# Modulation-row matmuls of the head loop spread over the attention-score hooks, with a new PSUM home and moved loads, stores and evacuation

A Trainium2 kernel in raw Bass, reviewed for correctness before it was run.

## The reference

~~~python
import math
import jax
import jax.numpy as jnp
from jax import lax
import numpy as np
D_MODEL = 1024
BATCH = 1
SEQ = 512
DEPTH = 1
DEC_BATCH = 1
DEC_SEQ = 32
PAST_LEN = 512
CHUNK = 64
HEAD_DIM = 64
N_HEADS = D_MODEL // HEAD_DIM
N_KV_HEADS = 4
GROUP = N_HEADS // N_KV_HEADS
WINDOW = 128
N_BUCKETS = 32
MAX_DISTANCE = 128
CONV_WIDTH = 3
D_CONV = D_MODEL
N_GROUPS = 8
EXPERTS_PER_GROUP = 8
N_EXPERTS = N_GROUPS * EXPERTS_PER_GROUP
TOP_K_IN_GROUP = 2
D_EXPERT = 512
EXPERT_BLOCK = 128
RMS_EPS = 1e-6
Q_COLS = N_HEADS * HEAD_DIM
KV_COLS = N_KV_HEADS * HEAD_DIM
COL_SIZES = (Q_COLS, KV_COLS, KV_COLS, D_CONV, D_CONV, D_CONV, D_MODEL, D_MODEL)
SPLIT_POINTS = tuple(int(v) for v in np.cumsum(COL_SIZES)[:-1])
IN_COLS = sum(COL_SIZES)
kernel_name = "hybrid_swa_shortconv_hiermoe_stream_step"
def rmsnorm(x, w):
    x32 = x.astype(jnp.float32)
    y = x32 * lax.rsqrt(jnp.mean(x32 * x32, axis=-1, keepdims=True) + RMS_EPS)
    return (y * w.astype(jnp.float32)).astype(x.dtype)
def t5_bucket(rel):
    half = N_BUCKETS // 2
    max_exact = half // 2
    n = jnp.abs(rel)
    far = max_exact + (jnp.log(jnp.maximum(n, 1).astype(jnp.float32) / max_exact)
                       / math.log(MAX_DISTANCE / max_exact) * (half - max_exact)).astype(jnp.int32)
    far = jnp.minimum(far, half - 1)
    return jnp.where(rel > 0, half, 0) + jnp.where(n < max_exact, n, far)
def window_sink_attention(q, k_all, v_all, n_past, past_valid, rel_bias, attn_sinks):
    bsz, t = q.shape[0], q.shape[1]
    cq = min(t, CHUNK)
    nc = t // cq
    n_keys = n_past + cq
    idx = jnp.arange(nc)[:, None] * cq + jnp.arange(n_keys)[None, :]
    kb = k_all[:, idx].astype(jnp.float32)
    vb = v_all[:, idx].astype(jnp.float32)
    valid = idx >= (0 if past_valid else n_past)
    rel = jnp.arange(n_keys)[None, :] - n_past - jnp.arange(cq)[:, None]
    bias = rel_bias.astype(jnp.float32)[t5_bucket(rel)]
    bias = jnp.transpose(bias, (2, 0, 1)).reshape(N_KV_HEADS, GROUP, cq, n_keys)
    qb = q.reshape(bsz, nc, cq, N_KV_HEADS, GROUP, HEAD_DIM).astype(jnp.float32)
    s = jnp.einsum("bnqkgd,bnskd->bnkgqs", qb, kb) * (HEAD_DIM ** -0.5) + bias
    s = jnp.where(valid[None, :, None, None, None, :], s, -jnp.inf)
    sink = attn_sinks.astype(jnp.float32).reshape(N_KV_HEADS, GROUP)[None, None, :, :, None, None]
    m = jnp.maximum(jnp.max(s, axis=-1, keepdims=True), sink)
    p = jnp.exp(s - m)
    den = jnp.sum(p, axis=-1, keepdims=True) + jnp.exp(sink - m)
    o = jnp.einsum("bnkgqs,bnskd->bnqkgd", p / den, vb)
    return o.reshape(bsz, t, N_HEADS * HEAD_DIM).astype(q.dtype)
def token_mixer(h, k_past, v_past, conv_past, past_valid, rel_bias, w_in, q_norm_w, k_norm_w,
                attn_sinks, conv_w, w_out):
    bsz, t, _ = h.shape
    n_past = k_past.shape[1]
    proj = h @ w_in
    q, k, v, b_g, c_g, u_in, g_a, g_c = jnp.split(proj, SPLIT_POINTS, axis=-1)
    q = rmsnorm(q.reshape(bsz, t, N_HEADS, HEAD_DIM), q_norm_w)
    k = rmsnorm(k.reshape(bsz, t, N_KV_HEADS, HEAD_DIM), k_norm_w)
    v = v.reshape(bsz, t, N_KV_HEADS, HEAD_DIM)
    k_all = jnp.concatenate([k_past, k], axis=1)
    v_all = jnp.concatenate([v_past, v], axis=1)
    attn = window_sink_attention(q, k_all, v_all, n_past, past_valid, rel_bias, attn_sinks)
    u_all = jnp.concatenate([conv_past, c_g * u_in], axis=1)
    conv = conv_w[0] * u_all[:, 0:t]
    for i in range(1, CONV_WIDTH):
        conv = conv + conv_w[i] * u_all[:, i:i + t]
    merged = jax.nn.sigmoid(g_a) * attn + jax.nn.sigmoid(g_c) * (b_g * conv)
    return (merged @ w_out, k_all[:, -n_past:], v_all[:, -n_past:], u_all[:, -(CONV_WIDTH - 1):])
def hierarchical_moe(h, w_router_group, b_router_group, w_router_expert, b_router_expert,
                     w_gate, w_up, w_down):
    lead = h.shape[:-1]
    hf = h.reshape(-1, D_MODEL)
    n = hf.shape[0]
    h32 = hf.astype(jnp.float32)
    g_prob = jax.nn.softmax(h32 @ w_router_group.astype(jnp.float32)
                            + b_router_group.astype(jnp.float32), axis=-1)
    g_w, g_idx = lax.top_k(g_prob, 1)
    e_logits = (jnp.einsum("nd,gde->nge", h32, w_router_expert.astype(jnp.float32))
                + b_router_expert.astype(jnp.float32))
    e_logits = jnp.take_along_axis(e_logits, g_idx[:, :, None], axis=1)[:, 0]
    e_w, e_idx = lax.top_k(jax.nn.softmax(e_logits, axis=-1), TOP_K_IN_GROUP)
    e_w = e_w / jnp.sum(e_w, axis=-1, keepdims=True)
    expert_id = g_idx * EXPERTS_PER_GROUP + e_idx
    combine_w = g_w * e_w
    n_assign = n * TOP_K_IN_GROUP
    flat_e = expert_id.reshape(-1)
    flat_tok = jnp.repeat(jnp.arange(n, dtype=jnp.int32), TOP_K_IN_GROUP)
    flat_w = combine_w.reshape(-1)
    order = jnp.argsort(flat_e)
    sorted_e = flat_e[order]
    counts = jnp.bincount(flat_e, length=N_EXPERTS)
    starts = jnp.cumsum(counts) - counts
    padded = (counts + EXPERT_BLOCK - 1) // EXPERT_BLOCK * EXPERT_BLOCK
    ends = jnp.cumsum(padded)
    dest = (ends - padded)[sorted_e] + jnp.arange(n_assign) - starts[sorted_e]
    n_rows = -(-n_assign // EXPERT_BLOCK) * EXPERT_BLOCK + N_EXPERTS * EXPERT_BLOCK
    n_blocks = n_rows // EXPERT_BLOCK
    tok_buf = jnp.full((n_rows,), n, jnp.int32).at[dest].set(flat_tok[order])
    w_buf = jnp.zeros((n_rows,), jnp.float32).at[dest].set(flat_w[order])
    block_e = jnp.minimum(jnp.searchsorted(ends, jnp.arange(n_blocks) * EXPERT_BLOCK, side="right"),
                          N_EXPERTS - 1)
    x_rows = jnp.concatenate([hf, jnp.zeros((1, D_MODEL), hf.dtype)], axis=0)[tok_buf]
    x_rows = x_rows.reshape(n_blocks, EXPERT_BLOCK, D_MODEL)
    def expert_block(args):
        xb, e = args
        return (jax.nn.silu(xb @ w_gate[e]) * (xb @ w_up[e])) @ w_down[e]
    y_rows = lax.map(expert_block, (x_rows, block_e)).reshape(n_rows, D_MODEL)
    y = jnp.zeros((n + 1, D_MODEL), jnp.float32).at[tok_buf].add(
        y_rows.astype(jnp.float32) * w_buf[:, None])
    return y[:n].astype(h.dtype).reshape(lead + (D_MODEL,))
def encoder_layer(x, c, k_past, v_past, conv_past, past_valid, rel_bias, w_ada, b_ada, norm1_w,
                  w_in, q_norm_w, k_norm_w, attn_sinks, conv_w, w_out, norm2_w, w_router_group,
                  b_router_group, w_router_expert, b_router_expert, w_gate, w_up, w_down):
    mod = (jax.nn.silu(c.astype(jnp.float32)) @ w_ada.astype(jnp.float32)
           + b_ada.astype(jnp.float32)).astype(x.dtype)[:, None, :]
    shift1, scale1, gate1, shift2, scale2, gate2 = jnp.split(mod, 6, axis=-1)
    h = rmsnorm(x, norm1_w) * (1 + scale1) + shift1
    mix, k_new, v_new, conv_new = token_mixer(h, k_past, v_past, conv_past, past_valid, rel_bias,
                                              w_in, q_norm_w, k_norm_w, attn_sinks, conv_w, w_out)
    x = x + gate1 * mix
    h = rmsnorm(x, norm2_w) * (1 + scale2) + shift2
    x = x + gate2 * hierarchical_moe(h, w_router_group, b_router_group, w_router_expert,
                                     b_router_expert, w_gate, w_up, w_down)
    return x, k_new, v_new, conv_new
def setup_inputs(seed: int = 0) -> dict:
    key = jax.random.key(seed)
    ks = jax.random.split(key, 26)
    f32 = jnp.float32
    L = DEPTH
    rows = min(WINDOW, PAST_LEN)
    def nrm(k, shape, scale):
        return jax.random.normal(k, shape, f32) * scale
    return {
        "x_prompt": nrm(ks[0], (BATCH, SEQ, D_MODEL), 1.0),
        "x_sample": nrm(ks[1], (DEC_BATCH, DEC_SEQ, D_MODEL), 1.0),
        "state_attn_k": nrm(ks[2], (L, DEC_BATCH, rows, N_KV_HEADS, HEAD_DIM), 1.0),
        "state_attn_v": nrm(ks[3], (L, DEC_BATCH, rows, N_KV_HEADS, HEAD_DIM), 1.0),
        "state_conv": nrm(ks[4], (L, DEC_BATCH, CONV_WIDTH - 1, D_CONV), 1.0),
        "c_prompt": nrm(ks[5], (BATCH, D_MODEL), 1.0),
        "c_sample": nrm(ks[6], (DEC_BATCH, D_MODEL), 1.0),
        "rel_bias": nrm(ks[7], (N_BUCKETS, N_HEADS), 0.5),
        "w_ada": nrm(ks[8], (L, D_MODEL, 6 * D_MODEL), D_MODEL ** -0.5),
        "b_ada": nrm(ks[9], (L, 6 * D_MODEL), 0.02),
        "norm1_w": 1.0 + nrm(ks[10], (L, D_MODEL), 0.05),
        "w_in": nrm(ks[11], (L, D_MODEL, IN_COLS), D_MODEL ** -0.5),
        "q_norm_w": 1.0 + nrm(ks[12], (L, HEAD_DIM), 0.05),
        "k_norm_w": 1.0 + nrm(ks[13], (L, HEAD_DIM), 0.05),
        "attn_sinks": nrm(ks[14], (L, N_HEADS), 1.0),
        "conv_w": nrm(ks[15], (L, CONV_WIDTH, D_CONV), CONV_WIDTH ** -0.5),
        "w_out": nrm(ks[16], (L, D_MODEL, D_MODEL), D_MODEL ** -0.5),
        "norm2_w": 1.0 + nrm(ks[17], (L, D_MODEL), 0.05),
        "w_router_group": nrm(ks[18], (L, D_MODEL, N_GROUPS), D_MODEL ** -0.5),
        "b_router_group": nrm(ks[19], (L, N_GROUPS), 0.01),
        "w_router_expert": nrm(ks[20], (L, N_GROUPS, D_MODEL, EXPERTS_PER_GROUP), D_MODEL ** -0.5),
        "b_router_expert": nrm(ks[21], (L, N_GROUPS, EXPERTS_PER_GROUP), 0.01),
        "w_gate": nrm(ks[22], (L, N_EXPERTS, D_MODEL, D_EXPERT), D_MODEL ** -0.5),
        "w_up": nrm(ks[23], (L, N_EXPERTS, D_MODEL, D_EXPERT), D_MODEL ** -0.5),
        "w_down": nrm(ks[24], (L, N_EXPERTS, D_EXPERT, D_MODEL), D_EXPERT ** -0.5),
    }
def reference(x_prompt, x_sample, state_attn_k, state_attn_v, state_conv, c_prompt, c_sample,
              rel_bias, w_ada, b_ada, norm1_w, w_in, q_norm_w, k_norm_w, attn_sinks, conv_w,
              w_out, norm2_w, w_router_group, b_router_group, w_router_expert, b_router_expert,
              w_gate, w_up, w_down):
    y_prompt, y_sample = x_prompt, x_sample
    bp = x_prompt.shape[0]
    kp, vp, cp, ks, vs, cs = [], [], [], [], [], []
    for l in range(DEPTH):
        zero_kv = jnp.zeros((bp, WINDOW, N_KV_HEADS, HEAD_DIM), x_prompt.dtype)
        zero_conv = jnp.zeros((bp, CONV_WIDTH - 1, D_CONV), x_prompt.dtype)
        y_prompt, k_new, v_new, c_new = encoder_layer(
            y_prompt, c_prompt, zero_kv, zero_kv, zero_conv, False, rel_bias, w_ada[l], b_ada[l],
            norm1_w[l], w_in[l], q_norm_w[l], k_norm_w[l], attn_sinks[l], conv_w[l], w_out[l],
            norm2_w[l], w_router_group[l], b_router_group[l], w_router_expert[l],
            b_router_expert[l], w_gate[l], w_up[l], w_down[l])
        kp.append(k_new)
        vp.append(v_new)
        cp.append(c_new)
        y_sample, k_new, v_new, c_new = encoder_layer(
            y_sample, c_sample, state_attn_k[l], state_attn_v[l], state_conv[l], True, rel_bias,
            w_ada[l], b_ada[l], norm1_w[l], w_in[l], q_norm_w[l], k_norm_w[l], attn_sinks[l],
            conv_w[l], w_out[l], norm2_w[l], w_router_group[l], b_router_group[l],
            w_router_expert[l], b_router_expert[l], w_gate[l], w_up[l], w_down[l])
        ks.append(k_new)
        vs.append(v_new)
        cs.append(c_new)
    new_attn_k_prompt = jnp.stack(kp)
    new_attn_v_prompt = jnp.stack(vp)
    new_conv_prompt = jnp.stack(cp)
    new_attn_k_sample = jnp.stack(ks)
    new_attn_v_sample = jnp.stack(vs)
    new_conv_sample = jnp.stack(cs)
    return (y_prompt, y_sample, new_attn_k_prompt, new_attn_v_prompt, new_conv_prompt,
            new_attn_k_sample, new_attn_v_sample, new_conv_sample)
_drawn_inputs = setup_inputs
def setup_inputs(seed=0):
    import zlib
    import numpy as np
    out = dict(_drawn_inputs(seed))
    spreads = {}
    factors = {'q_norm_w': 8.0, 'attn_sinks': 15.204, 'b_router_group': 8.0, 'b_router_expert': 5.416}
    for name, (base, spread) in spreads.items():
        noise = np.random.default_rng([zlib.crc32(name.encode()), seed]).standard_normal(out[name].shape)
        drawn = base * np.exp(spread * noise) if base else spread * noise
        out[name] = jnp.asarray(drawn.astype(out[name].dtype))
    for name, factor in factors.items():
        out[name] = (out[name] * factor).astype(out[name].dtype)
    return out
~~~

## The kernel before

This version passed the check below.

Parts that the change does not touch are left out, as marked.

~~~python
from contextlib import ExitStack
import concourse.bass as bass
from concourse import mybir
F32 = mybir.dt.float32
F32R = mybir.dt.float32r
BF16 = mybir.dt.bfloat16
F16 = mybir.dt.float16
U32 = mybir.dt.uint32
I32 = mybir.dt.int32
ALU = mybir.AluOpType
ACT = mybir.ActivationFunctionType
AX = mybir.AxisListType
P = 128
D = 1024
KT8 = D // P
SEQ = 512
DEC = 32
WIN = 128
HD = 64
NH = 16
NKV = 4
NG = 8
EPG = 8
NE = NG * EPG
DE = 512
EPS = 1e-6
PAD = 2
NT = PAD + SEQ + PAD + DEC
HALF = NT // 2
SAMP = PAD + SEQ + PAD
TILES = [(PAD + P * t, P, 0) for t in range(SEQ // P)] + [(SAMP, DEC, 1)]
NTT = len(TILES)
NTOK = SEQ + DEC
C_Q, C_K, C_V, C_B = 0, NH * HD, (NH + NKV) * HD, (NH + 2 * NKV) * HD
C_C, C_U, C_GA, C_GC = C_B + D, C_B + 2 * D, C_B + 3 * D, C_B + 4 * D
NJ = D // P
NREL = 384
MASKED = -1.0e30
CAP = 64
FIRST = 1
NSING = NE // 2
NDOUB = 17
NBLK = NSING + NDOUB
NBODY = NSING // 2
OOB = 2048.0
HOLE = 41
NLEAD = 4
ORDER = (0, 1, 4, 2, 3)
O_EXP, O_SING, O_DOUB = 0, NE + NDOUB, NE + NDOUB + NSING + 1
O_SUM = O_DOUB + NDOUB + 1
O_N = O_SUM + 2
# ... lines 52 to 65 left out
def encoder_step(nc, ins, outs):
    g = ins
    y_p, y_s, nk_p, nv_p, ncv_p, nk_s, nv_s, ncv_s = outs
    with ExitStack() as ctx:
        def sb(name, shape, dt=F32):
            return ctx.enter_context(nc.sbuf_tensor(name, shape, dt))
        def rounded(name, places):
            with ExitStack() as inner:
                at, tensors = 0, []
                for i, (off, n) in enumerate(places):
                    if off > at:
                        inner.enter_context(nc.sbuf_tensor(f"{name}_gap{i}", [P, off - at], F32))
                    tensors.append(inner.enter_context(nc.sbuf_tensor(f"{name}_r{i}", [P, n], F32R)))
                    at = off + n
            return [t[:, :] for t in tensors]
        def sem(name):
            return ctx.enter_context(nc.semaphore(name))
        mod_dram = nc.dram_tensor("mod_dram", [2, 6 * D], F32)
        bias_dram = nc.dram_tensor("bias_dram", [NH, NREL], F32)
        biasq_dram = nc.dram_tensor("biasq_dram", [NH, P, 2 * P], F32)
        h2_dram = nc.dram_tensor("h2_dram", [NTOK, D], F32).ap()
        w_dram = nc.dram_tensor("w_dram", [2 * NTOK, 2], F32).ap()
        yc_dram = nc.dram_tensor("yc_dram", [2 * NTOK, D], F32).ap()
        KV_HI = (0, 4096)
# ... lines 90 to 113 left out
        ARENA = 21024
        WV_AT = 12544
# ... lines 116 to 252 left out
        ps = ctx.enter_context(nc.psum_tensor("ps", [P, 8, 512], F32))
# ... lines 254 to 273 left out
        WI_COL = [C_Q, C_C, C_U, C_GC, C_GA, C_B]
# ... lines 275 to 292 left out
        setup_mm, fm_rdy, cpad_rdy, brow_rdy, pastT_rdy = (sem(n) for n in ("setup_mm", "fm_rdy", "cpad_rdy", "brow_rdy", "pastT_rdy"))
        ada_mm = sem("ada_mm")
        modrow_rdy, modT_mm, ab_rdy = sem("modrow_rdy"), sem("modT_mm"), sem("ab_rdy")
        rms_rdy, xn_rdy, xT_mm, hT_dve, hT_act = (sem(n) for n in ("rms_rdy", "xn_rdy", "xT_mm", "hT_dve", "hT_act"))
        hT_high, hT_low, w_high, w_low = (sem(n) for n in ("hT_high", "hT_low", "w_high", "w_low"))
        kv_high, kv_low = sem("kv_high"), sem("kv_low")
        wv_high, wv_low, hT_lowp = sem("wv_high"), sem("wv_low"), sem("hT_lowp")
        proj_mm, a_free, b_free, ss_mm, ss_used, sq_rdy = (sem(n) for n in (
            "proj_mm", "a_free", "b_free", "ss_mm", "ss_used", "sq_rdy"))
        kn_rdy, v_mm, v_rdy, outT_mm = sem("kn_rdy"), sem("v_mm"), sem("v_rdy"), sem("outT_mm")
        outT_rdy, wsl_ld, w_st = sem("outT_rdy"), [sem(f"wsl_ld{c}") for c in range(2)], sem("w_st")
        oT_used, ada_evac, qn_rdy, s_mm, ttr_done = (sem(n) for n in ("oT_used", "ada_evac", "qn_rdy", "s_mm", "ttr_done"))
        exp_rdy, pn_rdy, pT_mm, pT_rdy, pv_mm = (sem(n) for n in ("exp_rdy", "pn_rdy", "pT_mm", "pT_rdy", "pv_mm"))
        kcur_rdy = sem("kcur_rdy")
# ... lines 307 to 317 left out
            [sem(f"{n}{c}") for c in "sd"] for n in ("mxT_mm", "mxT_act", "mxT_dve", "silu_rdy", "hm_rdy", "hTm_mm", "hTm_rdy",
                                                   "y_mid", "y_dve", "y_free", "y_st"))
        fin_rdy = sem("fin_rdy")
        act_ch, dve_ch, pool_ch, pool_ch2 = (sem(n) for n in ("act_ch", "dve_ch", "pool_ch", "pool_ch2"))
        block = ctx.enter_context(nc.Block())
        def hold(eng):
            held_at[0] += 1
            at = held_at[0] - 1
            cell = held[:, at:at + 1] if at < 64 else misc[:, 1122 + at:1123 + at]
            if eng is nc.vector:
                return eng.tensor_copy(cell, epsc)
            return eng.tensor_tensor(cell, epsc, epsc, ALU.add)
        S_BANK = ((4, 6), (5, 7))
        PT_BANK = (4, 5)
        O_BANK, OS_BANK = 7, 6
        S_AT = (7, 7, 7, 7, 7)
        PV_AT = tuple((7, what, t) for what, t in (("T", 0), ("T", 1), ("V", 0), ("T", 2), ("V", 1), ("T", 3), ("V", 2), ("T", 4),
                                                   ("V", 3), ("V", 4)))
        ITEMS = [(t, hh) for t in range(NTT) for hh in range(2)]
        def window(t):
            if t == 0:
                return 0, P, P
            if t < 4:
                return P * (t - 1), 0, 2 * P
            return SEQ, 0, WIN + DEC
        def token_cols(t):
            c0, rows, _ = TILES[t]
            return slice(c0 - PAD if t in (0, 4) else c0, c0 + rows)
        def low_part(eng, t, k):
            c = token_cols(t)
            return eng.tensor_tensor(hT_lo[:, k, c], hT[:, k, c], hT_hi[:, k, c].bitcast(F32), ALU.subtract)
        LOWER, UPPER = slice(0, 4), slice(4, KT8)
        V_BANK = (6, 7, 4, 5, 4)
        @block.sync
        def _(sp):
            for t in range(NTT):
                sp.dma_start(xt[t][0:TILES[t][1], :], x_rows[t]).then_inc(tile_ld[t], 16)
            for c in range(4):
                sp.dma_start(wrows[c], w_ada[:, 2 * c:2 * c + 2, 0:2048]).then_inc(ada_ld[c], 16)
                if c == 1:
                    sp.dma_start(wv, w_in[:, :, C_V:C_V + 256]).then_inc(wv_ld, 16)
            sp.dma_start(wk, w_in[:, :, C_K:C_K + 256]).then_inc(wk_ld, 16)
            for i in range(6):
                sp.dma_start(wi[i], w_in[:, :, WI_COL[i]:WI_COL[i] + P]).then_inc(wi_ld[i], 16)
            sp.wait_ge(ada_mm, 4)
            sp.dma_start(wo_at[0].rearrange("p (k n) -> p k n", n=D), w_out[:, 0:3, :]).then_inc(wo_ld, 16)
            sp.wait_ge(v_mm, NTT)
            sp.wait_ge(proj_mm, 2)
            sp.dma_start(wstage[0], w_ada[:, :, 4 * 512:5 * 512]).then_inc(ada_ld[0], 16)
            for a in range(2):
                sp.wait_ge(kn_rdy, a + 1)
                for h in range(2):
                    sp.dma_start(kTd[HD * (1 - h):HD * (1 - h) + HD, 2 * a + h, :],
                                 kTd[HD * h:HD * h + HD, 2 * a + h, :]).then_inc(kdup_st, 16)
            sp.wait_ge(v_rdy, NTT)
            sp.dma_start(nv_p[0, 0].rearrange("s h d -> s (h d)"), vT[:, 3, :]).then_inc(out_st, 16)
            sp.dma_start(nv_s[0, 0, WIN - DEC:WIN].rearrange("s h d -> s (h d)"), vT[0:DEC, 5, :]).then_inc(out_st, 16)
            with sp.Fori(0, NJ - 1) as j:
                for i in range(6):
                    sp.wait_ge(proj_mm, 2 + 6 * j + i + 1)
                    sp.dma_start(wi[i], w_in[:, :, bass.ds(WI_COL[i] + P + P * j, P)]).then_inc(wi_ld[i], 16)
                    if i == 1:
                        sp.wait_ge(ada_mm, j + 5)
                        sp.dma_start(wstage[0], w_ada[:, :, bass.ds(5 * 512 + 512 * j, 512)]).then_inc(ada_ld[0], 16)
            sp.wait_ge(proj_mm, 2 + 6 * (NJ - 1) + 4)
            sp.dma_start(wo_at[1].rearrange("p (k n) -> p k n", n=D), w_out[:, 3:7, :]).then_inc(wo_ld, 16)
            sp.dma_start(wo_at[2], w_out[:, 7, :]).then_inc(wo_ld, 16)
            sp.wait_ge(kcur_rdy, 2 * NJ)
            sp.wait_ge(ada_st, 32 * NJ)
            sp.dma_start(g1bc[:, 0, :], bass.AP(mod_dram, 2 * D, [[0, P], [1, D]])).then_inc(g1_ld, 16)
            sp.wait_ge(ada_mm, 12)
            sp.dma_start(ws[:, 0, :], mats[0][FIRST]).then_inc(slot_ld[0], 16)
            sp.wait_ge(proj_mm, 2 + 6 * NJ)
            sp.wait_ge(merged_rdy, NJ)
            sp.wait_ge(ada_st, 32 * NJ)
            sp.wait_ge(g1_ld, 16 * 4)
            for q in range(4):
                sp.dma_start(xq[32 * q:32 * q + 32, :], g["x_sample"][0, :, 256 * q:256 * q + 256]).then_inc(mods_ld, 16)
                sp.dma_start(g1q[32 * q:32 * q + 32, :], bass.AP(mod_dram, 8 * D + 256 * q, [[0, 32], [1, 256]])).then_inc(mods_ld, 16)
            for dst, part in ((a2bc, 4), (b2bc, 3)):
                sp.dma_start(dst[0:DEC, 1, :], bass.AP(mod_dram, (6 + part) * D, [[0, DEC], [1, D]])).then_inc(mods_ld, 16)
            for s in range(2):
                sp.dma_start(g2bc[:, s, :], bass.AP(mod_dram, (6 * s + 5) * D, [[0, P], [1, D]])).then_inc(mods_ld, 16)
# ... lines 401 to 464 left out
        def _(pool):
# ... lines 466 to 477 left out
            pool.wait_ge(const_rdy, 7)
            pool.memset(cpad[:], 0.0).then_inc(zero_rdy, 1)
            pool.memset(small[:], 0.0).then_inc(zero_rdy, 1)
            pool.memset(bada, 0.0).then_inc(zero_rdy, 1)
            pool.wait_ge(zero_rdy, 3)
            pool.memset(small[:, 0:20], 1.0).then_inc(zero_rdy, 1)
# ... lines 484 to 489 left out
            for gq in range(4):
                src = bass.AP(g["b_ada"].tensor, P * gq, [[0, 2], [512, 12], [1, P]])
                pool.dma_start(bada[32 * gq:32 * gq + 2, :, :], src).then_inc(misc_ld, 16)
            pool.dma_start(sink, bass.AP(g["attn_sinks"].tensor, 0, [[0, P], [1, NH]])).then_inc(misc_ld, 16)
            def bias_spread(h0, h1):
# ... lines 495 to 500 left out
            def bias_load(j):
                src = bass.AP(biasq_dram, j * (2 * P * 2 * P), [[2 * P, P], [P * 2 * P, 2], [1, 2 * P]])
                pool.dma_start(bt, src).then_inc(bias_ld, 16)
            def ada_store(j):
                pool.wait_ge(ada_evac, j + 1)
                for s in range(2):
                    dst = bass.AP(mod_dram, j * 512 + (4 * 512 + 6 * D * s), [[P, 4], [1, P]])
                    pool.dma_start(dst, adaout[s:P:32, :]).then_inc(ada_st, 16)
            def halve(i, j, count):
                pool.wait_ge(wi_ld[i], 16 * j + 16)
                hold(nc.gpsimd)
                pool.tensor_copy(wi_hi[i], wi[i]).then_inc(w_high, 1)
                pool.wait_ge(w_high, count)
                pool.tensor_tensor(wi_lo[i], wi[i], wi_hi[i].bitcast(F32), ALU.subtract).then_inc(w_low, 1)
            pool.wait_ge(ada_mm, 1)
            pool.wait_ge(wv_ld, 16)
            pool.tensor_copy(wv_hi, wv).then_inc(wv_high, 1)
# ... lines 518 to 521 left out
            for t in range(NTT):
                pool.wait_ge(hT_high, t + 1)
                low_part(nc.gpsimd, t, UPPER).then_inc(hT_lowp, 1)
            pool.wait_ge(ada_mm, 2)
            for i in range(4):
                halve(i, 0, i + 1)
            bias_spread(2, NH)
            pool.wait_ge(kn_rdy, 2)
            halve(4, 0, 5)
            pool.wait_ge(kdup_st, 16 * 4)
            pool.wait_ge(v_rdy, NTT)
            pool.wait_ge(state_ld, 64)
            pool.tensor_copy(kcur[:, :], kTd[:, 0, :]).then_inc(kcur_rdy, 1)
            pool.tensor_copy(vcur[:, :, :], vT[:, :, 0:HD]).then_inc(kcur_rdy, 1)
            halve(5, 0, 6)
            pool.dma_start(wr[:, :, 0:NG], g["w_router_group"][0].rearrange("(p k) n -> p k n", p=P)).then_inc(router_ld, 16)
            for q in range(NG):
                pool.dma_start(wr[:, :, NG + EPG * q:NG + EPG * q + EPG], g["w_router_expert"][0, q].rearrange("(p k) e -> p k e", p=P)).then_inc(router_ld, 16)
            pool.dma_start(rb72[:, 0:NG], bass.AP(g["b_router_group"].tensor, 0, [[0, P], [1, NG]])).then_inc(router_ld, 16)
            pool.dma_start(rb72[:, NG:72], bass.AP(g["b_router_expert"].tensor, 0, [[0, P], [1, NE]])).then_inc(router_ld, 16)
            with pool.Fori(0, NJ - 1) as j:
                ada_store(j)
                for i in (0, 1):
                    halve(i, j + 1, 6 * j + (7 + i))
                pool.wait_ge(ttr_done, 10 * j + 10)
                pool.wait_ge(biasrow_st, 48)
                bias_load(j + 1)
                kv = (j + 1) // 2
                pool.tensor_copy(kcur[:, :], kTd[:, kv, :]).then_inc(kcur_rdy, 1)
                for i in (2, 3):
                    halve(i, j + 1, 6 * j + (7 + i))
                pool.wait_ge(pv_mm, 5 * j + 5)
                hold(nc.gpsimd)
                pool.tensor_copy(vcur[:, :, :], vT[:, :, bass.ds(HD * kv, HD)]).then_inc(kcur_rdy, 1)
                for i in (4, 5):
                    halve(i, j + 1, 6 * j + (7 + i))
            ada_store(NJ - 1)
            pool.wait_ge(pv_mm, 5 * NJ)
            hold(nc.gpsimd)
            pool.memset(kvcur[:, :], 0.0).then_inc(route_cst, 1)
            pool.wait_ge(route_cst, 1)
# ... lines 563 to 572 left out
            pool.wait_ge(mix_mm, NTT)
            pool.iota(val, [[2 * P, NTT], [1, 2]], base=-int(OOB), channel_multiplier=2,
                      allow_small_or_imprecise_dtypes=True).then_inc(route_cst, 1)
            ch(pool.memset(wsl[:, :], 0.0))
            chs = (ch, Chain(pool, pool_ch2))
            def gather(col, c):
                chs[c](pool.tensor_copy(cur[:, c:c + 1], toki[:, col]))
                hold(nc.gpsimd)
                pool.indirect_dma_start(
                    out=xg[c], out_offset=None, in_=h2_dram,
                    in_offset=bass.IndirectOffsetOnAxis(ap=cur[:, c:c + 1], axis=0),
                    bounds_check=NTOK - 1, oob_is_err=False).then_inc(xg_ld[c], 16)
            def gather_and_scatter(k, c, first):
# ... lines 586 to 588 left out
                pool.indirect_dma_start(
                    out=wsl[:, 2 * c:2 * c + 2], out_offset=None, in_=w_dram,
                    in_offset=bass.IndirectOffsetOnAxis(ap=cur[:, 2 + c:3 + c], axis=0),
                    bounds_check=2 * NTOK - 1, oob_is_err=False).then_inc(wsl_ld[c], 16)
# ... lines 593 to 616 left out
            pool.memset(obuf[0:1, O_SING:O_SUM], 0.0).then_inc(flag_rdy, 1)
            pool.tensor_scalar(full[0:1, :], iota64[0:1, 1:NE:2], total, None, ALU.is_lt).then_inc(flag_rdy, 1)
            pool.tensor_tensor(stab[0:1, 0:1], ends[0:1, 2 * NE - 1:2 * NE], ends[0:1, NE - 1:NE], ALU.subtract).then_inc(flag_rdy, 1)
            pool.wait_ge(flag_rdy, 3)
            pool.tensor_scalar(singles, iota64[0:1, 0:NE:2], total, None, ALU.is_lt).then_inc(flag_rdy, 1)
            half = full[0:1, HOLE // 2:HOLE // 2 + 1]
            pool.tensor_tensor(half, half, shift_e[0:1, NE - 1:NE], ALU.subtract).then_inc(flag_rdy, 1)
            pool.tensor_scalar(doubles, iota64[0:1, 0:NDOUB], stab[0:1, 0:1], None, ALU.is_lt).then_inc(flag_rdy, 1)
            pool.wait_ge(flag_rdy, 6)
            pool.tensor_tensor(singles, singles, full[0:1, :], ALU.add).then_inc(flag_rdy, 1)
# ... lines 627 to 654 left out
            chs[1].leave(NBODY - NLEAD)
            with pool.Fori(NBODY - NLEAD, NDOUB) as k:
                chs[1].enter(k, 2, NBODY - NLEAD)
                doubles_at(k)
        @block.tensor
        def _(pe):
            pe.wait_ge(const_rdy, 7)
            pe.wait_ge(rows_ld, 16 * 9)
            nc.tensor.transpose(ps[:, 6, 0:R_ALL], pack[:, :], ident[0:R_ALL, 0:R_ALL]).then_inc(setup_mm, 1)
            pe.wait_ge(state_ld, 64)
            nc.tensor.matmul(ps[0:NH, 4, 0:NREL], relb[0:32, :], onehot[0:32, :], start=True, stop=True).then_inc(setup_mm, 1)
            pe.wait_ge(fm_rdy, 1)
            for a in range(2):
                last = nc.tensor.transpose(ps[:, 6, P + P * a:2 * P + P * a], pastk[:, P * a:P * a + P], ident[:, :])
            last.then_inc(setup_mm, 1)
            def ada(c, stage, bank, col, count):
                pe.wait_ge(ada_ld[stage], count)
                for k in range(KT8):
                    for q in range(4):
                        last = nc.tensor.matmul(ps[32 * q:32 * q + 32, bank, col:col + P], cpad[:, k, :],
                                                wstage[stage][:, k, P * q:P * q + P],
                                                start=(k == 0), stop=(k == KT8 - 1))
                last.then_inc(ada_mm, 1)
            def x_transposes(t):
                _, rows, _ = TILES[t]
                b = 2 * (t % 3)
                pe.wait_ge(xn_rdy, t + 1)
                if t >= 3:
                    pe.wait_ge(hT_dve, 4 * (t - 2))
                    pe.wait_ge(hT_act, 4 * (t - 2))
                for k in range(KT8):
                    last = nc.tensor.transpose(ps[:, b + k // 4, P * (k % 4):P * (k % 4) + rows],
                                               xt[t][0:rows, P * k:P * k + P], ident[0:rows, 0:rows])
                last.then_inc(xT_mm, 1)
            for t in range(2):
                x_transposes(t)
            pe.wait_ge(cpad_rdy, 1)
            pe.wait_ge(brow_rdy, 1)
            pe.wait_ge(fm_rdy, 1)
            pe.wait_ge(pastT_rdy, 1)
            for c in range(4):
                pe.wait_ge(ada_ld[c], 16)
                for kk in range(2):
                    for b in range(4):
                        for q in range(4):
                            last = nc.tensor.matmul(ps[32 * q:32 * q + 32, 4 + b, 0:P], cpad[:, 2 * c + kk, :],
                                                    wrows[c][:, kk, 512 * b + P * q:512 * b + P * q + P],
                                                    start=(c == 0 and kk == 0), stop=(c == 3 and kk == 1))
                last.then_inc(ada_mm, 1)
            pe.wait_ge(modrow_rdy, 1)
            for c in range(4):
# ... lines 706 to 709 left out
            def project(w_hi, w_lo, buf, hooks=()):
                for k in range(KT8):
                    for part, (w, x) in enumerate(((w_hi, hT_hi), (w_hi, hT_lo), (w_lo, hT_hi))):
                        for h in range(2):
                            last = nc.tensor.matmul(ps[:, 2 * buf + h, 0:HALF], w[:, k, :],
                                                    x[:, k, HALF * h:HALF * h + HALF],
                                                    start=(k == 0 and part == 0), stop=(k == KT8 - 1 and part == 2))
                    if k == KT8 - 1:
                        last.then_inc(proj_mm, 1)
# ... lines 719 to 767 left out
            def turn(j):
                def step(i, buf, free, count, hooks=()):
                    pe.wait_ge(w_low, 6 * j + (i + 1))
                    pe.wait_ge(free, count)
                    project(wi_hi[i], wi_lo[i], buf, hooks)
                def q_sumsq():
                    pe.wait_ge(sq_rdy, j + 3)
                    pe.wait_ge(oT_used, j + 1)
                    sumsq()
                def scores(t):
                    c0, _, _ = TILES[t]
                    k0, _, n = window(t)
                    if isinstance(j, int) and t == 0:
                        pe.wait_ge(outT_rdy, 2)
                    if t == 0:
                        pe.wait_ge(qn_rdy, j + 1)
                        pe.wait_ge(kcur_rdy, 2 * j + 2)
                        pe.wait_ge(ss_used, 3 + j)
                    if t == 1:
                        pe.wait_ge(ada_evac, j + 1)
                    if t >= 2:
                        pe.wait_ge(ttr_done, 10 * j + (2 * t - 2))
                    for hh in range(2):
                        nc.tensor.matmul(ps[:, S_BANK[t % 2][hh], 0:n], qT[HD * hh:HD * hh + HD, c0:c0 + P],
                                         kcur[HD * hh:HD * hh + HD, k0:k0 + n], start=True, stop=True).then_inc(s_mm, 1)
                def p_transposes(t):
                    _, w0, n = window(t)
                    pe.wait_ge(pn_rdy, 5 * j + (t + 1))
                    if t >= 2:
                        pe.wait_ge(pT_rdy, 5 * j + (t - 1))
                    for kk in range(w0 // P, 2):
                        m = min(P, n - P * kk + w0)
                        for hh in range(2):
                            at = 2 * P * kk + P * hh
                            last = nc.tensor.transpose(ps[0:m, PT_BANK[t % 2], at:at + P],
                                                       s_all[:, 2 * t + hh, P * kk:P * kk + m], ident[:, :])
                    last.then_inc(pT_mm, 1)
                def p_times_v(t):
                    rows = TILES[t][1]
                    _, w0, n = window(t)
                    pe.wait_ge(pT_rdy, 5 * j + (t + 1))
                    first = w0 // P
                    for kk in range(first, 2):
                        m = min(P, n - P * kk + w0)
                        tile = (t - 1 + kk) if t < 4 else 4 + kk
                        for hh in range(2):
                            r = slice(HD * hh, HD * hh + HD)
                            dst = ps[r, O_BANK, P * t:P * t + P] if t < 4 else ps[r, OS_BANK, 0:DEC]
                            last = nc.tensor.matmul(dst, vcur[0:m, tile, :], pT[0:m, t % 2, kk, hh, 0:rows],
                                                    start=(kk == first), stop=(kk == 1))
                    last.then_inc(pv_mm, 1)
                step(0, 0, a_free, 1 + 3 * j)
                step(1, 1, b_free, 1 + 3 * j, [(1, q_sumsq)])
                ada(None, 0, 5, 0, 16 * j + 32)
                if isinstance(j, int):
                    k_rows_out()
                step(2, 0, a_free, 2 + 3 * j, [(k, scores, t) for t, k in enumerate(S_AT)])
                step(3, 1, b_free, 2 + 3 * j)
                step(4, 0, a_free, 3 + 3 * j, [(k, p_transposes if what == "T" else p_times_v, t) for k, what, t in PV_AT])
                step(5, 1, b_free, 3 + 3 * j)
            turn(0)
            with pe.Fori(1, NJ) as j:
                turn(j)
            pe.wait_ge(wo_ld, 48)
            pe.wait_ge(merged_rdy, NJ - 1)
            def mix(n, hooks=()):
                t = ORDER[n]
                c0, rows, _ = TILES[t]
                pe.wait_ge((a_free, b_free)[n % 2], 1 + 3 * NJ)
                if n >= 2:
                    pe.wait_ge(mix_used, n - 1)
# ... lines 839 to 1005 left out
        def _(act):
# ... lines 1007 to 1033 left out
            for t, (c0, rows, s) in enumerate(TILES):
# ... lines 1035 to 1039 left out
                act.wait_ge(hT_act, 4 * (t + 1))
                act.wait_ge(ada_mm, 4)
                c = token_cols(t)
                nc.scalar.activation(hT_hi[:, UPPER, c], hT[:, UPPER, c], ACT.Copy).then_inc(hT_high, 1)
            act.wait_ge(wk_ld, 16)
            nc.scalar.activation(wk_hi, wk, ACT.Copy).then_inc(kv_high, 1)
            def square(free, count, src=qraw):
                act.wait_ge(free, count)
                nc.scalar.activation(q2, src, ACT.Square).then_inc(sq_rdy, 1)
            def root(count):
                act.wait_ge(ss_mm, count)
                nc.scalar.activation(halves(rq), ps[:, 6:8, 0:HALF], ACT.Sqrt, bias=epsc, scale=1.0 / HD).then_inc(ss_used, 1)
            def v_out(t):
# ... lines 1053 to 1063 left out
            def turn(j):
# ... lines 1065 to 1070 left out
                act.wait_ge(proj_mm, 6 * j + 4)
                nc.scalar.activation(halves(cbuf), both(1), ACT.Copy).then_inc(b_free, 1)
                for i, (t, hh) in enumerate(ITEMS):
                    rows = TILES[t][1]
# ... lines 1075 to 1081 left out
                act.wait_ge(proj_mm, 6 * j + 6)
                nc.scalar.activation(halves(sgc), both(1), ACT.Sigmoid).then_inc(b_free, 1)
                for t, (_, rows, _) in enumerate(TILES):
                    act.wait_ge(pT_mm, 5 * j + (t + 1))
# ... lines 1086 to 1106 left out
            for dst, part in ((a2bc, 4), (b2bc, 3)):
                act.dma_start(dst[:, 0, :], bass.AP(mod_dram, part * D, [[0, P], [1, D]])).then_inc(g1_ld, 16)
            act.dma_start(n2bc, bass.AP(g["norm2_w"].tensor, 0, [[0, P], [1, D]])).then_inc(g1_ld, 16)
            act.wait_ge(outT_rdy, 3)
# ... lines 1111 to 1179 left out
        def _(dve):
            ch = Chain(dve, dve_ch)
            V = nc.vector
# ... lines 1183 to 1186 left out
            for t, (_, rows, _) in enumerate(TILES):
                V.tensor_scalar(xt[t][0:rows, :], xt[t][0:rows, :], rstd[0:rows, t:t + 1], None, ALU.mult).then_inc(xn_rdy, 1)
            dve.wait_ge(setup_mm, 3)
            for a in range(2):
# ... lines 1191 to 1193 left out
            last.then_inc(pastT_rdy, 1)
            dve.wait_ge(ada_mm, 4)
            dve.wait_ge(misc_ld, 16 * 5)
            V.tensor_tensor(modrow, ps[:, 4:8, 0:P], bada[:, 0:4, :], ALU.add).then_inc(modrow_rdy, 1)
            dve.wait_ge(modT_mm, 1)
            modT = ps[:, 6, :].rearrange("p (m c q s) -> p m c q s", m=2, c=2, q=4)
# ... lines 1200 to 1221 left out
            def k_out(a):
                dve.wait_ge(proj_mm, a + 1)
                V.tensor_copy(halves(kraw[a]), both(a)).then_inc((a_free, b_free)[a], 1)
            k_out(0)
            for a in range(2):
                dve.wait_ge(ss_used, a + 1)
                ch(V.reciprocal(rq, rq))
                if a == 0:
                    k_out(1)
                dve.wait_ge((a_free, b_free)[a], 1)
                for h in range(2):
                    for c0, k0, n in ((PAD, 0, SEQ), (SAMP, SEQ + WIN, DEC)):
# ... lines 1234 to 1240 left out
            V.memset(cv[:, 0:PAD], 0.0).then_inc(oT_used, 1)
            dve.wait_ge(oT_used, 1)
            for i in (8, 9):
                V.memset(s_all[:, i, :], 0.0)
            ch(V.memset(qT[:, NT:SAMP + P], 0.0))
            def turn(j):
                dve.wait_ge(proj_mm, 6 * j + 3)
                V.tensor_copy(halves(qraw), both(0)).then_inc(a_free, 1)
                V.tensor_copy(skp, sink[:, bass.ds(2 * j, 2)])
                V.tensor_scalar(nskp, sink[:, bass.ds(2 * j, 2)], -1.0, None, ALU.mult)
                dve.wait_ge(ss_used, 3 + j)
                ch(V.reciprocal(rq, rq))
                dve.wait_ge(a_free, 2 + 3 * j)
                V.scalar_tensor_tensor(out=qT[:, 0:NT], in0=qraw, scalar=fm[:, R_QN:R_QN + 1], in1=rq,
                                       op0=ALU.mult, op1=ALU.mult).then_inc(qn_rdy, 1)
                dve.wait_ge(ada_mm, j + 5)
                V.tensor_tensor(adaout, ps[:, 5, 0:P], bada[:, j + 4, :], ALU.add).then_inc(ada_evac, 1)
                if isinstance(j, int):
                    for i, rows in enumerate((WIN, DEC)):
                        dve.wait_ge(outT_mm, 4)
                        V.tensor_copy(kout[0:rows, i, :].rearrange("p (b a d) -> p a b d", b=2, a=2),
                                      ps[0:rows, 4:8:2, 2 * HD * i:2 * HD * i + 2 * HD].rearrange("p a (b d) -> p a b d", b=2)).then_inc(outT_rdy, 1)
                dve.wait_ge(bias_ld, 16 * j + 16)
                V.memset(bt[0:HD, :, 3 * HD:4 * HD], MASKED)
                ch(V.memset(bt[HD:P, :, 0:HD], MASKED))
                for i, (t, hh) in enumerate(ITEMS):
                    rows = TILES[t][1]
                    _, w0, n = window(t)
                    dve.wait_ge(s_mm, 10 * j + (i + 1))
                    hold(nc.vector)
                    V.tensor_tensor_reduce(out=s_all[0:rows, i, w0:w0 + n], in0=ps[0:rows, S_BANK[t % 2][hh], 0:n],
                                           in1=bt[0:rows, hh, w0:w0 + n], scale=-float(HD) ** -0.5, scalar=nskp[0:rows, hh:hh + 1],
                                           op0=ALU.add, op1=ALU.min, accum_out=negm[0:rows, i:i + 1]).then_inc(ttr_done, 1)
                dve.wait_ge(proj_mm, 6 * j + 5)
                dve.wait_ge(b_free, 2 + 3 * j)
                V.tensor_tensor(halves(cu), both(0), halves(cbuf), ALU.mult).then_inc(a_free, 1)
                dve.wait_ge(exp_rdy, j + 1)
                ch(V.tensor_tensor(den, den, es, ALU.add))
                ch(V.reciprocal(den, den))
                for i, (t, hh) in enumerate(ITEMS):
                    rows = TILES[t][1]
                    _, w0, n = window(t)
                    last = V.tensor_scalar(s_all[0:rows, i, w0:w0 + n], s_all[0:rows, i, w0:w0 + n], den[0:rows, i:i + 1],
                                           None, ALU.mult)
                    if hh == 1:
                        last.then_inc(pn_rdy, 1)
                dve.wait_ge(a_free, 3 + 3 * j)
                ch(V.tensor_copy(cu[:, SAMP - PAD:SAMP], fm[:, R_ST:R_ST + 16].rearrange("p (r k) -> p r k", r=2)[:, :, j]))
                V.tensor_copy(convo[:, 0:2, j], cu[:, PAD + SEQ - 2:PAD + SEQ])
                V.tensor_copy(convo[:, 2:4, j], cu[:, NT - 2:NT])
                cw = [fm[:, bass.ds(j + (R_CW + 8 * r), 1)] for r in range(3)]
                ch(V.tensor_scalar(cv[:, 2:NT], cu[:, 0:NT - 2], cw[0], None, ALU.mult))
                for r in (1, 2):
                    ch(V.scalar_tensor_tensor(out=cv[:, 2:NT], in0=cu[:, r:NT - 2 + r], scalar=cw[r], in1=cv[:, 2:NT],
                                              op0=ALU.mult, op1=ALU.add))
                dve.wait_ge(b_free, 3 + 3 * j)
                ch(V.tensor_tensor(cv, cv, sgc, ALU.mult))
                dve.wait_ge(pv_mm, 5 * j + 5)
# ... lines 1299 to 1302 left out
                dve.wait_ge(proj_mm, 6 * j + 8)
                if isinstance(j, int):
                    dve.wait_ge(kout_st, 32)
                V.tensor_tensor(halves(tB), both(1), halves(cv), ALU.mult).then_inc(b_free, 1)
                dve.wait_ge(b_free, 4 + 3 * j)
                V.tensor_tensor(merged[:, j, :], tB, tmpA, ALU.add).then_inc(merged_rdy, 1)
                dve.wait_ge(ada_st, 32 * j + 32)
# ... lines 1310 to 1404 left out
            dve.wait_ge(slot_mm, 1)
            V.tensor_scalar(cur[:, 0:1], ps[:, 4, 0:1], 1024.0, None, ALU.add).then_inc(table_rdy, 1)
            ch(V.tensor_copy(sd, sdi))
            ch(V.tensor_scalar(sd[:, NE:NE + 1], sd[:, NE:NE + 1], sd[:, 0:1], 1.0, ALU.add, ALU.max))
# ... lines 1409 to 1438 left out
            dve.wait_ge(items_mm, 1)
            V.tensor_scalar(oinfo[0:1, O_EXP:O_EXP + NE + NDOUB], ps[0:1, 5, 0:NE + NDOUB], float(NE - 1), None, ALU.min).then_inc(oinfo_rdy, 1)
            ch(V.tensor_copy(desti, dest))
            V.tensor_scalar(dblk, desti, 7, None, ALU.logical_shift_right)
# ... lines 1443 to 1447 left out
            dve.wait_ge(slot_mm, 2)
            V.tensor_scalar(dsti[:, 0:NBLK], ps[:, 6, 0:NBLK], OOB, None, ALU.add).then_inc(table_rdy, 1)
            dve.wait_ge(table_rdy, 2)
            V.tensor_scalar(toki[:, :], dsti[:, :], 1, None, ALU.logical_shift_right).then_inc(table_rdy, 1)
            used = step[0:1, 0:NSING]
            ch(V.tensor_scalar(used, iota64[0:1, 0:NE:2], ends_s[0:1, NE - 1:NE], None, ALU.is_lt))
            ch(V.tensor_reduce(obuf[0:1, O_SUM:O_SUM + 1], used, AX.X, ALU.add))
            ch(V.tensor_tensor(obuf[0:1, O_SUM + 1:O_SUM + 2], ends[0:1, 2 * NE - 1:2 * NE], ends[0:1, NE - 1:NE], ALU.subtract))
            V.tensor_scalar(oinfo[0:1, O_SUM:O_SUM + 2], obuf[0:1, O_SUM:O_SUM + 2], 1.0, None, ALU.add).then_inc(used_rdy, 1)
            dve.wait_ge(exps_rdy, 1)
            ch(V.tensor_reduce(gsum, gexp, AX.X, ALU.add))
# ... lines 1459 to 1470 left out
            def hidden(k, c, up_done, down_done):
# ... lines 1472 to 1480 left out
                hold(nc.vector)
                V.tensor_scalar(yb[c], g2bc[:, 0, :], wsl[:, 2 * c:2 * c + 1], None, ALU.mult).then_inc(y_mid[c], 1)
                dve.wait_ge(y_mid[c], 2 * k + 1)
                V.scalar_tensor_tensor(out=yb[c], in0=g2bc[:, 1, :], scalar=wsl[:, 2 * c + 1:2 * c + 2], in1=yb[c],
# ... lines 1485 to 1527 left out
_INS = ["x_prompt", "x_sample", "state_attn_k", "state_attn_v", "state_conv", "c_prompt", "c_sample", "rel_bias",
        "w_ada", "b_ada", "norm1_w", "w_in", "q_norm_w", "k_norm_w", "attn_sinks", "conv_w", "w_out", "norm2_w",
        "w_router_group", "b_router_group", "w_router_expert", "b_router_expert", "w_gate", "w_up", "w_down"]
_OUTS = [(1, SEQ, D), (1, DEC, D), (1, 1, WIN, NKV, HD), (1, 1, WIN, NKV, HD), (1, 1, 2, D),
         (1, 1, WIN, NKV, HD), (1, 1, WIN, NKV, HD), (1, 1, 2, D)]
def kernel(**inputs):
# ... lines 1534 to 1542 left out
    for name, a in arrays.items():
        aps[name[3:]] = nc.dram_tensor(name, a.shape, _mybir.dt.from_np(a.dtype), kind="ExternalInput").ap()
    outs = [nc.dram_tensor(f"out_{i}", shape, F32, kind="ExternalOutput").ap() for i, shape in enumerate(_OUTS)]
# ... lines 1546 to 1549 left out
~~~

## The change

Each turn of the head loop computes one 512-column slice of the adaLN modulation as 32 small matmuls, which used to run as one block between projection steps 1 and 2. The change cuts the block into four parts of two `k` values. It issues them after the scores of tiles 1 to 4, so the PE has work while the VectorE reduces score tiles. The result moves from bank 5 to the unused tail of bank 3 (`ADA_BANK, ADA_COL = 3, 3 * P`), so tile 1's scores need not wait for its evacuation. The evacuation, the store and the next weight load move later to match.

~~~diff
--- before.py
+++ after.py
@@ -329,8 +329,9 @@
             return eng.tensor_tensor(cell, epsc, epsc, ALU.add)
         S_BANK = ((4, 6), (5, 7))
         PT_BANK = (4, 5)
         O_BANK, OS_BANK = 7, 6
+        ADA_BANK, ADA_COL = 3, 3 * P
         S_AT = (7, 7, 7, 7, 7)
         PV_AT = tuple((7, what, t) for what, t in (("T", 0), ("T", 1), ("V", 0), ("T", 2), ("V", 1), ("T", 3), ("V", 2), ("T", 4),
                                                    ("V", 3), ("V", 4)))
         ITEMS = [(t, hh) for t in range(NTT) for hh in range(2)]
@@ -375,9 +376,9 @@
             with sp.Fori(0, NJ - 1) as j:
                 for i in range(6):
                     sp.wait_ge(proj_mm, 2 + 6 * j + i + 1)
                     sp.dma_start(wi[i], w_in[:, :, bass.ds(WI_COL[i] + P + P * j, P)]).then_inc(wi_ld[i], 16)
-                    if i == 1:
+                    if i == 2:
                         sp.wait_ge(ada_mm, j + 5)
                         sp.dma_start(wstage[0], w_ada[:, :, bass.ds(5 * 512 + 512 * j, 512)]).then_inc(ada_ld[0], 16)
             sp.wait_ge(proj_mm, 2 + 6 * (NJ - 1) + 4)
             sp.dma_start(wo_at[1].rearrange("p (k n) -> p k n", n=D), w_out[:, 3:7, :]).then_inc(wo_ld, 16)
@@ -539,12 +540,12 @@
                 pool.dma_start(wr[:, :, NG + EPG * q:NG + EPG * q + EPG], g["w_router_expert"][0, q].rearrange("(p k) e -> p k e", p=P)).then_inc(router_ld, 16)
             pool.dma_start(rb72[:, 0:NG], bass.AP(g["b_router_group"].tensor, 0, [[0, P], [1, NG]])).then_inc(router_ld, 16)
             pool.dma_start(rb72[:, NG:72], bass.AP(g["b_router_expert"].tensor, 0, [[0, P], [1, NE]])).then_inc(router_ld, 16)
             with pool.Fori(0, NJ - 1) as j:
-                ada_store(j)
                 for i in (0, 1):
                     halve(i, j + 1, 6 * j + (7 + i))
                 pool.wait_ge(ttr_done, 10 * j + 10)
+                ada_store(j)
                 pool.wait_ge(biasrow_st, 48)
                 bias_load(j + 1)
                 kv = (j + 1) // 2
                 pool.tensor_copy(kcur[:, :], kTd[:, kv, :]).then_inc(kcur_rdy, 1)
@@ -666,16 +667,21 @@
             pe.wait_ge(fm_rdy, 1)
             for a in range(2):
                 last = nc.tensor.transpose(ps[:, 6, P + P * a:2 * P + P * a], pastk[:, P * a:P * a + P], ident[:, :])
             last.then_inc(setup_mm, 1)
-            def ada(c, stage, bank, col, count):
-                pe.wait_ge(ada_ld[stage], count)
-                for k in range(KT8):
+            def ada(j, part):
+                if part == 0:
+                    pe.wait_ge(ada_ld[0], 16 * j + 32)
+                    pe.wait_ge(b_free, 2 + 3 * j)
+                    if not isinstance(j, int):
+                        pe.wait_ge(ada_evac, j)
+                for k in (2 * part, 2 * part + 1):
                     for q in range(4):
-                        last = nc.tensor.matmul(ps[32 * q:32 * q + 32, bank, col:col + P], cpad[:, k, :],
-                                                wstage[stage][:, k, P * q:P * q + P],
+                        last = nc.tensor.matmul(ps[32 * q:32 * q + 32, ADA_BANK, ADA_COL:ADA_COL + P], cpad[:, k, :],
+                                                wstage[0][:, k, P * q:P * q + P],
                                                 start=(k == 0), stop=(k == KT8 - 1))
-                last.then_inc(ada_mm, 1)
+                if part == 3:
+                    last.then_inc(ada_mm, 1)
             def x_transposes(t):
                 _, rows, _ = TILES[t]
                 b = 2 * (t % 3)
                 pe.wait_ge(xn_rdy, t + 1)
@@ -782,15 +788,15 @@
                     if t == 0:
                         pe.wait_ge(qn_rdy, j + 1)
                         pe.wait_ge(kcur_rdy, 2 * j + 2)
                         pe.wait_ge(ss_used, 3 + j)
-                    if t == 1:
-                        pe.wait_ge(ada_evac, j + 1)
                     if t >= 2:
                         pe.wait_ge(ttr_done, 10 * j + (2 * t - 2))
                     for hh in range(2):
                         nc.tensor.matmul(ps[:, S_BANK[t % 2][hh], 0:n], qT[HD * hh:HD * hh + HD, c0:c0 + P],
                                          kcur[HD * hh:HD * hh + HD, k0:k0 + n], start=True, stop=True).then_inc(s_mm, 1)
+                    if t >= 1:
+                        ada(j, t - 1)
                 def p_transposes(t):
                     _, w0, n = window(t)
                     pe.wait_ge(pn_rdy, 5 * j + (t + 1))
                     if t >= 2:
@@ -817,9 +823,8 @@
                                                     start=(kk == first), stop=(kk == 1))
                     last.then_inc(pv_mm, 1)
                 step(0, 0, a_free, 1 + 3 * j)
                 step(1, 1, b_free, 1 + 3 * j, [(1, q_sumsq)])
-                ada(None, 0, 5, 0, 16 * j + 32)
                 if isinstance(j, int):
                     k_rows_out()
                 step(2, 0, a_free, 2 + 3 * j, [(k, scores, t) for t, k in enumerate(S_AT)])
                 step(3, 1, b_free, 2 + 3 * j)
@@ -1252,10 +1257,8 @@
                 ch(V.reciprocal(rq, rq))
                 dve.wait_ge(a_free, 2 + 3 * j)
                 V.scalar_tensor_tensor(out=qT[:, 0:NT], in0=qraw, scalar=fm[:, R_QN:R_QN + 1], in1=rq,
                                        op0=ALU.mult, op1=ALU.mult).then_inc(qn_rdy, 1)
-                dve.wait_ge(ada_mm, j + 5)
-                V.tensor_tensor(adaout, ps[:, 5, 0:P], bada[:, j + 4, :], ALU.add).then_inc(ada_evac, 1)
                 if isinstance(j, int):
                     for i, rows in enumerate((WIN, DEC)):
                         dve.wait_ge(outT_mm, 4)
                         V.tensor_copy(kout[0:rows, i, :].rearrange("p (b a d) -> p a b d", b=2, a=2),
@@ -1270,8 +1273,10 @@
                     hold(nc.vector)
                     V.tensor_tensor_reduce(out=s_all[0:rows, i, w0:w0 + n], in0=ps[0:rows, S_BANK[t % 2][hh], 0:n],
                                            in1=bt[0:rows, hh, w0:w0 + n], scale=-float(HD) ** -0.5, scalar=nskp[0:rows, hh:hh + 1],
                                            op0=ALU.add, op1=ALU.min, accum_out=negm[0:rows, i:i + 1]).then_inc(ttr_done, 1)
+                dve.wait_ge(ada_mm, j + 5)
+                V.tensor_tensor(adaout, ps[:, ADA_BANK, ADA_COL:ADA_COL + P], bada[:, j + 4, :], ALU.add).then_inc(ada_evac, 1)
                 dve.wait_ge(proj_mm, 6 * j + 5)
                 dve.wait_ge(b_free, 2 + 3 * j)
                 V.tensor_tensor(halves(cu), both(0), halves(cbuf), ALU.mult).then_inc(a_free, 1)
                 dve.wait_ge(exp_rdy, j + 1)
~~~

## The check

The check is the build for the chip, then a run in the instruction-level simulator with its race detector on. The run must end, and the outputs must be finite and agree with the reference within bounds. The ways it can end:

A. it passes
B. a data race: two accesses to the same memory (SBUF, PSUM or DRAM) that nothing orders, a PSUM bank conflict among them
C. a semaphore race: a wait that different increments can meet, or an increment or clear that is not ordered with a wait and can change what the wait sees
D. deadlock or hang: instructions wait on each other for ever, whether the build finds the cycle, the simulator stops, or the run times out
E. NaN or inf turns up in an output or on the way
F. wrong values: finite, but they differ from the reference by more than the check allows
G. a read of memory that was never written or still holds another tile's data, or an access out of bounds
H. the build refuses the kernel: no space, an operand or instruction that the hardware rules do not allow, or a check of the builder such as low-precision accumulation
I. the chip stops the program with an error

## The review, before the run

**Layout.** `NT` is 2+512+2+32 = 548, so `HALF` is 274. Projection buffer 1 uses columns 0:274 of banks 2 and 3, and the modulation slice uses columns 384:512 of bank 3. The bytes are disjoint, but the bank is shared.

**Accumulation bits.** All four parts run in step 2's hooks at `k` = 7, and step 2 projects into banks 0 and 1. Scores go to banks 4 to 7, so no other `start=True` reaches bank 3 between part 0 and part 3. Step 3's start clears bank 3's bits, not its data, after the group has ended. Safe.

**Before part 0.** Step 1's result in banks 2 and 3 is copied by ACT into `cbuf`, which raises `b_free` to 2+3j. Part 0 has `pe.wait_ge(b_free, 2 + 3 * j)`. It also waits for `ada_evac` >= j, so the previous slice has been read. Safe.

**After part 3.** The next PE work is step 3, which projects into buffer 1 and so writes banks 2 and 3 on all partitions. Its waits are `w_low` >= 6j+4 and `b_free` >= 2+3j. The first comes from a weight split done in the previous turn or in setup. The second was already met before part 0. Neither depends on `ada_evac`.

The VectorE reads `ps[:, ADA_BANK, ADA_COL:ADA_COL + P]` only after all ten `tensor_tensor_reduce` calls and `dve.wait_ge(ada_mm, j + 5)`. When part 3 ends, the PE can go straight into step 3's 48 matmuls, half of them into bank 3. The VectorE may still have tile 4's reductions to finish before it reads that bank. Nothing orders that read with the writes, in any of the eight turns.

The Trainium skill's PSUM page says a TensorE write and a VectorE read in the same bank and 32-partition quadrant collide even at disjoint columns, and that guarding must be by bank. Both accesses span all four quadrants. ACT's `sgc` read of bank 3 after step 3 is also unordered with the VectorE read.

The old code kept banks exclusive. Bank 5 was protected by `pe.wait_ge(ada_evac, j + 1)` at tile 1's scores, and that wait is removed. Setup treats banks the same way: the past-key transposes go to bank 6 from column 128 yet wait for `fm_rdy`, and the first modulation matmuls use columns 0:128 yet wait for `pastT_rdy`. Those waits make sense for bank exclusion.

Steps 4 and 5 are covered. Step 4 needs `a_free` 3+3j, which the VectorE raises after its evacuation, and step 5 follows step 4 on the PE.

**Counts.**
- `ada_ld[0]`: 16 from setup, 16 from the first staged load, then 16 per SP trip. Turn j needs 16j+32, which trip j-1 supplies.
- `ada_mm`: 4 from setup plus one per turn, so `j + 5` and the final 12 match.
- `ada_st`: 32 per turn, as before.

**Reuse.**
- `wstage[0]` is reloaded only after `ada_mm` j+5.
- `adaout` is rewritten only after `dve.wait_ge(ada_st, 32 * j + 32)` at the end of the turn.

**Deadlock.**
- SP now waits for `ada_mm` after posting `wi[0]` to `wi[2]`. Pool needs only `wi[0]` and `wi[1]` before its `ttr_done` wait.
- The scores need nothing that SP posts later.
- `ada_store(j)` after `ttr_done` waits for an evacuation that itself needs only PE progress. No cycle.

**Values.** The order of `k` and the operands are unchanged. Step 3 does not write columns 384:512, so a byte-exact model would give the right numbers.

**Least trust:** the VectorE evacuation of bank 3 against step 3's projection. A pass would need a detector that compares PSUM by address only.

Chances: A 17%, B 75%, C 1%, D 2%, E 1%, F 2%, G 1%, H 0.5%, I 0.5%.

Forecast: B.

## The result

The version failed with a data race.

~~~text
PsumBankConflict: PSUM bank conflict (core 0): DVE READ(ps) and the earlier PE WRITE(ps) both use PSUM bank 3, partitions 0-31, and nothing orders them: the earlier instruction is PE instruction #610 and engine DVE is only synchronized with PE instructions through #592. Two engines may not access one 2048-byte PSUM bank within the same 32-partition quadrant at the same time, reads included and whether or not their bytes overlap (here partitions 0-127 on PE and 0-127 on DVE): the bank is one single-ported RAM per partition and the hardware does not arbitrate. On trn2 the NEFF runs to completion and NRT reports TRAINIUM_NC_ERROR_TYPE_PSUM_COLLISION (NRT_EXEC_COMPLETED_WITH_ERR, code 1004), a colliding read can return corrupted data and a colliding Activation or DVE write is mostly dropped; measured for every pairing of a PE write, an Activation read or write and a DVE read or write in one block, clean across quadrants and across banks. Order the two with a semaphore wait, or put them on different banks. (neuron-cc's scheduler fences such pairs, in a pass concourse does not run; Tile serializes the accesses to each PSUM bank.)
Prior Instruction I-2082 :  PE Matmult out=[dt.float32@ps_set+1536:[[4096, 128], [1, 274]]] in=[dt.float32r@ws_r2_set+1370:[[4384, 128], [1, 274]], dt.float32r@ws_r3_set+3328:[[4096, 128], [1, 128]]] start_tensor_calc=False stop_tensor_calc=False tile_size=(128, 128) tile_position=(0, 0) 
Current Instruction I-4529 : DVE TensorTensor wait:S[ada_mm]>=5 out=[dt.float32@arena_set+18444:[[21024, 128], [1, 128]]] in=[dt.float32@ps_set+1920:[[4096, 128], [1, 128]], dt.float32@arena_set+19596:[[21024, 128], [1, 128]]] op=AluOpType.add  update:S[ada_evac]++1
~~~

## The repair

A later version passed the same check. Against the failing version:

~~~diff
--- before.py
+++ after.py
@@ -324,19 +324,19 @@
             held_at[0] += 1
             at = held_at[0] - 1
             cell = held[:, at:at + 1] if at < 64 else misc[:, 1122 + at:1123 + at]
             if eng is nc.vector:
                 return eng.tensor_copy(cell, epsc)
             return eng.tensor_tensor(cell, epsc, epsc, ALU.add)
         S_BANK = ((4, 6), (5, 7))
         PT_BANK = (4, 5)
         O_BANK, OS_BANK = 7, 6
-        ADA_BANK, ADA_COL = 3, 3 * P
+        ADA_BANK, ADA_COL = 1, 3 * P
         S_AT = (7, 7, 7, 7, 7)
         PV_AT = tuple((7, what, t) for what, t in (("T", 0), ("T", 1), ("V", 0), ("T", 2), ("V", 1), ("T", 3), ("V", 2), ("T", 4),
                                                    ("V", 3), ("V", 4)))
         ITEMS = [(t, hh) for t in range(NTT) for hh in range(2)]
         def window(t):
             if t == 0:
                 return 0, P, P
             if t < 4:
                 return P * (t - 1), 0, 2 * P
@@ -665,21 +665,18 @@
             pe.wait_ge(state_ld, 64)
             nc.tensor.matmul(ps[0:NH, 4, 0:NREL], relb[0:32, :], onehot[0:32, :], start=True, stop=True).then_inc(setup_mm, 1)
             pe.wait_ge(fm_rdy, 1)
             for a in range(2):
                 last = nc.tensor.transpose(ps[:, 6, P + P * a:2 * P + P * a], pastk[:, P * a:P * a + P], ident[:, :])
             last.then_inc(setup_mm, 1)
             def ada(j, part):
                 if part == 0:
                     pe.wait_ge(ada_ld[0], 16 * j + 32)
-                    pe.wait_ge(b_free, 2 + 3 * j)
-                    if not isinstance(j, int):
-                        pe.wait_ge(ada_evac, j)
                 for k in (2 * part, 2 * part + 1):
                     for q in range(4):
                         last = nc.tensor.matmul(ps[32 * q:32 * q + 32, ADA_BANK, ADA_COL:ADA_COL + P], cpad[:, k, :],
                                                 wstage[0][:, k, P * q:P * q + P],
                                                 start=(k == 0), stop=(k == KT8 - 1))
                 if part == 3:
                     last.then_inc(ada_mm, 1)
             def x_transposes(t):
                 _, rows, _ = TILES[t]
~~~

## Which parts matter

Each of these was run through the same check:

- only the part of the repair at lines 333 to 333 (from `ADA_BANK, ADA_COL = 3, 3 * P`) of the failing version: passed the check
- only the part of the repair at lines 674 to 676 (from `pe.wait_ge(b_free, 2 + 3 * j)`) of the failing version: failed with a data race ("PsumBankConflict: PSUM bank conflict (core 0): PE WRITE(ps) and the earlier Activation READ(ps) both use PSUM bank 3, partitions 0-31, and nothing orders them: the earlier instruction is Activation instruction #63 and engine PE is only synchronized with Activation instructions through #60. Two engines may not access one 2048-byte PSUM bank within the same 32-partition quadrant at the same time, reads included and whether or not their bytes overlap (here partitions 0-127 on Activation and 0-31 on PE): the bank is one single-ported RAM per partition and th")

## Why

**The fault.** The change puts the modulation slice at `ADA_BANK, ADA_COL = 3, 3 * P`, which is columns 384:512 of bank 3. Projection buffer 1 also owns bank 3: `project` writes `ps[:, 2 * buf + h, 0:HALF]`, and with `buf` 1 and `h` 1 that is columns 0:274. The bytes never meet, but the bank is the same and both sides cover all partitions.

VectorE reads the slice in `V.tensor_tensor(adaout, ps[:, ADA_BANK, ADA_COL:ADA_COL + P], ...)`, after the ten score reductions and `dve.wait_ge(ada_mm, j + 5)`. That wait orders the read only after part 3 of the modulation matmuls. Meanwhile the PE continues into `step(3, 1, b_free, 2 + 3 * j)`. Its waits are `w_low` and `b_free`, and neither depends on this turn's `ada_evac` increment. Step 3 therefore writes bank 3 with nothing ordering it against the read.

**The message.** The VectorE instruction waits for `ada_mm` >= 5, which is `j + 5` with j = 0, so it belongs to turn 0. It reads at `ps_set+1920` = 3·512 + 384. The PE instruction writes 274 columns at `ps_set+1536` = 3·512, the start of bank 3.

Its moving operand starts at 1370 = 2·548 + 274 in rows of 4384 = 8·548. That is `k` = 2, `h` = 1, if the tensor starts at the operand's base. PE #610 is 18 past #592, and step 3 issues six matmuls per `k`. If #592 is the last matmul of part 3 and waits are not numbered, #610 is the last matmul of `k` = 2. The two readings agree.

**The repair.** Changing the bank to 1 is the cure; run alone, it passed. Bank 1 belongs to buffer 0, which step 2 has just filled. Step 3 no longer touches the slice's bank.

The next PE writer of bank 1 is step 4, which waits for `a_free` 3 + 3j. VectorE raises that with the `cu` multiply, which it issues after the evacuation. The `cu` multiply reads bank 1 as well, but VectorE reaches it only after `ada_mm` j + 5, when the modulation matmuls have ended. So the order is real, and the check is not merely silenced.

**The removed waits.** Dropping `pe.wait_ge(b_free, 2 + 3 * j)` and the `ada_evac` wait cures nothing. Run alone, with the slice still in bank 3, it failed on a PE write against an Activation read. That fits part 0 meeting the `cbuf` copy of step 1, which `b_free` had held apart.

In bank 1 both waits are redundant. Step 2 has already waited for `a_free` 2 + 3j, and the previous turn's evacuation precedes an `a_free` increment that the PE has already waited for. The moved weight load, the moved store and the split into four parts stay in the passing version, so they are not at fault.

**Not settled.** No run shows whether Activation's `sgc` read of bank 3 would also have been reported against the evacuation. Keeping bank 3 and adding `pe.wait_ge(ada_evac, j + 1)` before step 3 should also order the pair, at the price of a PE stall; not run.

## On a chip

Yes, whenever the two accesses overlap in time: the Trainium skill's PSUM page reports that a TensorE write and a VectorE read in one bank and quadrant raise `PSUM_COLLISION` (status 1004) even at disjoint columns, and that the colliding read mostly returns wrong data. Here that read fills `adaout`, which is stored to `mod_dram` as modulation values. This rests on that page and the tool message; this kernel was not shown running on a chip.

## The review in hindsight

The forecast was right, and on the pair that the tool named. The deciding step was to ask what the PE does after part 3, list step 3's waits, and note that "Neither depends on `ada_evac`". Treating the bank as the unit, after showing columns 0:274 and 384:512 to be disjoint, turned that into a conflict.

Its account of the entry side also held. It credited `pe.wait_ge(b_free, 2 + 3 * j)` with guarding part 0 against Activation's `cbuf` copy, and the run that dropped that wait together with the `ada_evac` wait, in bank 3, failed on a PE write against an Activation read.

Its remark that steps 4 and 5 are covered, because `a_free` 3+3j is raised after the evacuation, contains the reason why bank 1 works. The further conflict it claimed, Activation's `sgc` read against the evacuation, was not confirmed by any run.

## What to carry to other kernels

When a result moves into the unused columns of a PSUM bank, list every engine that touches any byte of that bank and check both sides: what must finish before the first write, and what the writer of the other columns waits for before it starts again. Disjoint columns do not help, because the Trainium skill's PSUM page says to guard PSUM by bank and quadrant. Prefer a bank whose next writer already waits for a semaphore that the reading engine raises after the evacuation; here that choice also made the explicit `b_free` wait unnecessary. The bank's other readers, and any accumulation group still open in it, need their own check.
